# A change to a kernel

A Trainium2 kernel in Tile for eight cores. Each change is traced through the code before it is run; then its result is given, and at the end why.

## The inputs

From the reference program:

~~~python
D_MODEL = 1024
BATCH = 1
SEQ = 1024
DEPTH = 1
MEM_LEN = 256
FOX_HEAD_DIM = 64
FOX_WIDTH = D_MODEL // 2
FOX_HEADS = FOX_WIDTH // FOX_HEAD_DIM
HGRN_KDIM = 128
HGRN_VDIM = 128
HGRN_WIDTH = D_MODEL - FOX_WIDTH
HGRN_HEADS = HGRN_WIDTH // HGRN_VDIM
IN_COLS = 3 * FOX_WIDTH + FOX_HEADS + 4 * HGRN_WIDTH
XATTN_HEADS = 4
XATTN_HEAD_DIM = D_MODEL // XATTN_HEADS
D_FF = 2816
CONV_WIDTH = 3
Q_BLOCK = 128
HGRN_CHUNK = 64
LN_EPS = 1e-5
RMS_EPS = 1e-6
ALPHA = (2.0 * DEPTH) ** 0.25
BETA = (8.0 * DEPTH) ** -0.25
kernel_name = 'hymba_fox_hgrn2_convffn_deepnorm'
_drawn_inputs = setup_float32
def setup_float32(seed: int = 0) -> dict:
    key = jax.random.key(0)
    ks = jax.random.split(key, 24)
    f32 = jnp.float32
    nrm = lambda k, shp, s: jax.random.normal(k, shp, f32) * s
    d_is = D_MODEL ** -0.5
    col_scale = jnp.concatenate([
        jnp.ones((2 * FOX_WIDTH,), f32), jnp.full((FOX_WIDTH,), BETA, f32),
        jnp.ones((FOX_HEADS + 2 * HGRN_WIDTH,), f32), jnp.full((HGRN_WIDTH,), BETA, f32),
        jnp.ones((HGRN_WIDTH,), f32)])
    kv_scale = jnp.concatenate([jnp.ones((D_MODEL,), f32), jnp.full((D_MODEL,), BETA, f32)])
    return {
        'x': nrm(ks[0], (BATCH, SEQ, D_MODEL), 1.0),
        'mem': nrm(ks[1], (BATCH, MEM_LEN, D_MODEL), 1.0),
        'w_in': nrm(ks[2], (DEPTH, D_MODEL, IN_COLS), d_is) * col_scale,
        'b_fox_f': jax.random.uniform(ks[3], (DEPTH, FOX_HEADS), f32, 1.0, 4.0),
        'hgrn_lb_logits': nrm(ks[4], (DEPTH + 1, HGRN_WIDTH), 0.5),
        'hgrn_norm_g': 1.0 + nrm(ks[5], (DEPTH, HGRN_WIDTH), 0.02),
        'w_out': nrm(ks[6], (DEPTH, D_MODEL, D_MODEL), d_is * BETA),
        'ln1_g': 1.0 + nrm(ks[7], (DEPTH, D_MODEL), 0.02),
        'ln1_b': nrm(ks[8], (DEPTH, D_MODEL), 0.02),
        'xa_wq': nrm(ks[9], (DEPTH, D_MODEL, D_MODEL), d_is),
        'xa_wkv': nrm(ks[10], (DEPTH, D_MODEL, 2 * D_MODEL), d_is) * kv_scale,
        'xa_wo': nrm(ks[11], (DEPTH, D_MODEL, D_MODEL), d_is * BETA),
        'ln2_g': 1.0 + nrm(ks[12], (DEPTH, D_MODEL), 0.02),
        'ln2_b': nrm(ks[13], (DEPTH, D_MODEL), 0.02),
        'ffn_w_up': nrm(ks[14], (DEPTH, D_MODEL, 2 * D_FF), d_is),
        'ffn_conv_w': nrm(ks[15], (DEPTH, CONV_WIDTH, 2 * D_FF), CONV_WIDTH ** -0.5),
        'ffn_conv_b': nrm(ks[16], (DEPTH, 2 * D_FF), 0.02),
        'ffn_w_down': nrm(ks[17], (DEPTH, D_FF, D_MODEL), D_FF ** -0.5 * BETA),
        'ln3_g': 1.0 + nrm(ks[18], (DEPTH, D_MODEL), 0.02),
        'ln3_b': nrm(ks[19], (DEPTH, D_MODEL), 0.02),
    }
def setup_float32(seed=0):
    import zlib
    import numpy as np
    out = dict(_drawn_inputs(seed))
    spreads = {}
    factors = {'hgrn_norm_g': 21.463,
     'ln1_g': 2.74,
     'ln1_b': 2.898,
     'ln2_g': 2.772,
     'ffn_conv_b': 6.77,
     'ln3_g': 8.447,
     'ln3_b': 8.259,
     'ln2_b': 6.306}
    for name, (base, spread) in spreads.items():
        noise = np.random.default_rng([zlib.crc32(name.encode()), seed]).standard_normal(out[name].shape)
        drawn = base * np.exp(spread * noise) if base else spread * noise
        out[name] = __import__('jax').numpy.asarray(drawn.astype(out[name].dtype))
    for name, factor in factors.items():
        out[name] = (out[name] * factor).astype(out[name].dtype)
    return out
def setup_inputs():
    return {k: jnp.asarray(v).astype(jnp.bfloat16) for k, v in setup_float32(0).items()}
~~~

## The kernel

This version passes the check below. Parts that the changes do not touch are left out, as marked.

~~~python
import math
import ml_dtypes
import numpy as np
from concourse import bass, mybir
from concourse.replica_groups import PhysicalAddress, get_dma_mask_from_physical, logical_to_physical_core_id
F = mybir.dt.float32
B = mybir.dt.bfloat16
U16 = mybir.dt.uint16
ACT = mybir.ActivationFunctionType
ALU = mybir.AluOpType
AX = mybir.AxisListType
ALPHA = 2.0 ** 0.25
NEG = -1.0e30
GROUPS = [list(range(8))]
NT = 130
DEPTH = 4
LAG = 8
def input_shard_spec():
    return {}
def _consts():
    i = np.arange(128)
    ident = np.eye(128)
# ... lines 23 to 29 left out
    cf = np.concatenate([tri, np.ones((128, 128)), flags], axis=1)
# ... lines 31 to 37 left out
def kernel(tc, ins, outs):
# ... lines 39 to 51 left out
    vp = nc.vector.partition_id()
    tp = nc.tensor.partition_id()
    V, S, G, T = nc.vector, nc.scalar, nc.gpsimd, nc.tensor
    ET = mybir.EngineType
# ... lines 56 to 58 left out
    def load(out_ap, in_ap):
        d = nc.sync.dma_start(out=out_ap, in_=in_ap)
        if len(bulk) >= DEPTH:
            tc.add_manual_dep(getattr(d, "ins", d), getattr(bulk[-DEPTH], "ins", bulk[-DEPTH]).name, sync_dep, reason="pace loads")
        bulk.append(d)
        return d
    with (
        tc.sbuf_pool(name="pers", bufs=1) as P,
        tc.psum_pool(name="psum", bufs=1) as PS,
        tc.manual_schedule(engines=eng),
    ):
        turn = {}
        def ring(tag, n):
            i = turn.get(tag, 0)
            turn[tag] = i + 1
            return f"{tag}_{i % n}"
        def b1(shape, dtype=F, name="b1"):
            return PS.tile(shape, dtype, name=name, tag=ring("b1", 4), bufs=1)
        def s2(shape, dtype=F, name="s2"):
            return PS.tile(shape, dtype, name=name, tag=ring("s2", 2), bufs=1)
        def warm(n):
            wt = b1([128, 512], name="wt")
            for _ in range(n):
                T.matmul(wt[:], lhsT=ident, rhs=wsrc[:], start=True, stop=True)
        S.preload_act_table_set("sigmoid_and_others")
        cb = P.tile([128, 640], B, name="cb")
        cf = P.tile([128, 272], F, name="cf")
        cu = P.tile([128, 4, 128], U16, name="cu")
        xT = P.tile([128, 8, 1026], B, name="xT", tag="xT")
        kvR = P.tile([128, 8, 512], B, name="kvR")
        sinR = P.tile([128, 8, 128], B, name="sinR")
        foxR = P.tile([64, 8, NT], B, name="foxR")
        hgR = P.tile([128, 8, NT], B, name="hgR")
        prh = P.tile([128, 3], F, name="prh")
        prm = P.tile([128, 32], F, name="prm")
        cvw = P.tile([128, 4, 44], F, name="cvw")
        onesN = P.tile([128, 128], B, name="onesN")
        onesV = P.tile([128, 128], B, name="onesV")
        eps6 = P.tile([128, 1], F, name="eps6")
        eps5 = P.tile([128, 1], F, name="eps5")
        qz = P.tile([128, 72], B, name="qz")
        xraw = P.tile([128, 8, 1024], B, name="xraw", tag="wup0")
        ident = cb[:, 0:128]
        cm_qk, cm_kq = cb[:, 128:256], cb[:, 256:384]
        aI_hi, aI_lo = cb[:, 384:512], cb[:, 512:640]
        tri_f, ones_f = cf[:, 0:128], cf[:, 128:256]
        wm = {}
        def wmat(name):
            wm[name] = P.tile([128, 8, 1024], B, name=name, tag="wm", bufs=3)
            return wm[name]
        A_cm = tc.sbuf_pool(name="stA", bufs=1, side="left")
        A = A_cm.__enter__()
        A1_cm = tc.sbuf_pool(name="stA1", bufs=1, side="right")
        A1 = A1_cm.__enter__()
        whg = A1.tile([128, 4, 8, 128], B, name="whg")
        wqk = A1.tile([128, 8, 128], B, name="wqk")
        wvf = A1.tile([128, 8, 65], B, name="wvf")
        wkv = A1.tile([128, 8, 256], B, name="wkv")
        memr = A1.tile([128, 2, 1024], B, name="memr")
        bfx = A.tile([128, 1], B, name="bfx")
        pinA = A.tile([3, 128], B, name="pinA")
        pinB = A.tile([32, 128], B, name="pinB")
        cwr = A.tile([44, 4, 128], B, name="cwr")
        def ldx(t):
            nc.sync.dma_start(out=xraw[:, t, :], in_=x_d[t * 128:(t + 1) * 128, :])
        def ldhg(s):
            nc.sync.dma_start(out=whg[:, s], in_=win[:, :, bass.ds(1544 + s * 512 + sph * 128, 128)])
# ... lines 126 to 155 left out
        def ldup(w, c0, n, dep=None, ks=range(8)):
            for k in ks:
                d = load(w[:, k, :, 0:n * 128], wup_d[:, k, :, c0 * 128:(c0 + n) * 128])
                if dep is not None and k == ks[0]:
                    tc.add_manual_dep(getattr(d, "ins", d), getattr(dep, "ins", dep).name, sync_dep, reason="exchange first")
        wsrc = P.tile([128, 512], B, name="wsrc")
        G.memset(wsrc[:], 0.0)
        G.memset(xT[:, :, 0:2], 0.0)
        rst = A.tile([128, 512], F, name="rst")
        G.memset(rst[:], 1.0)
        G.memset(rst[:].rearrange("p (c l) -> p c l", l=128)[:, :, 0:1], 0.0)
        qa = A.tile([128, 1024], B, name="qa")
        ka = A.tile([128, 1024], B, name="ka")
# ... lines 169 to 172 left out
        va = A.tile([128, 8, 128], B, name="va")
# ... lines 174 to 179 left out
        qe = A.tile([128, 4, 512], B, name="qe")
        ke = A.tile([128, 4, 512], B, name="ke")
        G.memset(qe[:], 0.0)
        G.memset(ke[:], 0.0)
        foxS = A.tile([64, 8, NT], B, name="foxS")
# ... lines 185 to 194 left out
        wup = [P.tile([128, 8, 2, 512], B, name="wup0", tag="wup0")]
# ... lines 196 to 198 left out
        pp = s2([128, 3], B, name="pp")
        T.transpose(pp[:], pinA[:], ident[0:3, 0:3])
        V.tensor_copy(prh[:], pp[:])
        dlb = A.tile([128, 1], F, name="dlb")
        oml = A.tile([128, 1], F, name="oml")
# ... lines 204 to 208 left out
        sg = A.tile([128, 512], F, name="sg", tag="fa")
        S.activation(sg[:], zp[:], ACT.Sigmoid, scale=-1.0)
        kk = A.tile([128, 512], F, name="kk")
        V.tensor_scalar(kk[:], sg[:], oml[:], None, op0=ALU.mult)
        kkb = A.tile([128, 512], B, name="kkb")
# ... lines 214 to 217 left out
        sgg = A.tile([128, 512], F, name="sgg", tag="fb")
        S.activation(sgg[:], gp[:], ACT.Sigmoid)
        S.preload_act_table_set("natural_log_exp_and_others")
        logf = A.tile([128, 512], F, name="logf", tag="fc")
        S.activation(logf[:], kk[:], ACT.Ln, bias=1.0, scale=-1.0)
        gate = A.tile([128, 512], B, name="gate")
        V.scalar_tensor_tensor(gate[:], gp[:], prh[:, 2:3], sgg[:], op0=ALU.mult, op1=ALU.mult)
        xf = A.tile([128, 8], F, name="xf")
        for hh in range(2):
# ... lines 227 to 233 left out
        ab = A.tile([128, 8], F, name="ab")
        V.scalar_tensor_tensor(ab[:], xf[:], -1.0, xf[:], op0=ALU.mult, op1=ALU.max)
        e8 = A.tile([128, 8], F, name="e8")
        S.activation(e8[:], ab[:], ACT.Exp, scale=-1.0)
        l8 = A.tile([128, 8], F, name="l8")
        S.activation(l8[:], e8[:], ACT.Ln, bias=1.0)
        cum = A.tile([128, 512], F, name="cum")
        V.tensor_tensor_scan(cum[:], rst[:], logf[:], 0.0, op0=ALU.mult, op1=ALU.add)
        lf = A.tile([128, 8], F, name="lf")
        V.scalar_tensor_tensor(lf[:], xf[:], 0.0, l8[:], op0=ALU.min, op1=ALU.subtract)
        lfi = A.tile([128, 8], F, name="lfi")
        V.tensor_tensor_scan(lfi[:], ones_f[:, 0:8], lf[:], 0.0, op0=ALU.mult, op1=ALU.add)
        lfx = A.tile([128, 8], F, name="lfx")
        V.tensor_tensor(lfx[:], lfi[:], lf[:], op=ALU.subtract)
        ev = A.tile([128, 6, 512], F, name="ev")
        ee = A.tile([128, 8, 512], B, name="ee")
        dl = A.tile([128, 4], F, name="dl")
        c4 = cum[:].rearrange("p (c l) -> p c l", l=128)
        def level(li, h, E1):
            cv = cum[:].rearrange("p (n s h) -> p n s h", s=2, h=h)
            dv = ev[:, li, :].rearrange("p (n s h) -> p n s h", s=2, h=h)
            nb = 512 // (2 * h)
            bnd = cv[:, :, 0, h - 1:h].to_broadcast([128, nb, h])
            E1.tensor_tensor(dv[:, :, 0, :], bnd, cv[:, :, 0, :], op=ALU.subtract)
            E1.tensor_tensor(dv[:, :, 1, :], cv[:, :, 1, :], bnd, op=ALU.subtract)
        G.tensor_tensor(ev[:, 5, :].rearrange("p (c l) -> p c l", l=128), c4[:, :, 127:128].to_broadcast([128, 4, 128]), c4, op=ALU.subtract)
        S.activation(dl[:], c4[:, :, 127], ACT.Exp)
        for li, h in enumerate((64, 32, 16, 8)):
            level(li, h, G)
        for hh in range(2):
# ... lines 264 to 267 left out
            if hh == 0:
# ... lines 269 to 271 left out
                nsp = A.tile([128, 3, 8], B, name="nsp")
                nc_ = A.tile([128, 8], F, name="nc_")
                V.tensor_scalar(nc_[:], pcs[:], -1.0, None, op0=ALU.mult)
                V.tensor_copy(nsp[:, 0, :], nc_[:])
                r1 = A.tile([128, 8], F, name="r1")
# ... lines 277 to 282 left out
        for hh in range(2):
# ... lines 284 to 288 left out
        dv = ev[:, 4, :].rearrange("p (n h) -> p n h", h=8)
        G.tensor_tensor(dv, cv, cv[:, :, 3:4].to_broadcast([128, 64, 8]), op=ALU.subtract)
        G.tensor_scalar(ev[:, 4, :], ev[:, 4, :], 80.0, -80.0, op0=ALU.min, op1=ALU.max)
        mx = A.tile([128, 8], F, name="mx")
        msp = A.tile([128, 2, 8], B, name="msp")
        def rowmax(i):
            n = (i + 1) * 128
            sc = s2([128, 1024], name="sc")
            for c0 in range(0, n, 512):
                c1 = min(n, c0 + 512)
                T.matmul(sc[:, c0:c1], lhsT=qa[0:67, i * 128:n], rhs=ka[0:67, c0:c1], start=True, stop=c1 != n)
            T.matmul(sc[:, n - 128:n], lhsT=ident, rhs=cm_qk, start=False, stop=True)
            V.tensor_reduce(mx[:, i:i + 1], sc[:, 0:n], axis=AX.X, op=ALU.max, negate=True)
        def maxrow(g):
            q4 = slice(g * 4, g * 4 + 4)
            V.tensor_copy(msp[:, 0, q4], mx[:, q4])
            V.tensor_tensor(msp[:, 1, q4], mx[:, q4], msp[:, 0, q4], op=ALU.subtract)
        def maxrow_t(g):
            pr = b1([2, 512], name="pr2")
            for j in range(4):
                T.matmul(pr[:, j * 128:(j + 1) * 128], lhsT=msp[:, :, g * 4 + j], rhs=ident, start=True, stop=True)
            S.copy(qa[96:98, g * 512:(g + 1) * 512], pr[:])
        phv = b1([128, 4, 128], name="phv")
        def vproj(i):
            for k in range(8):
                T.matmul(phv[:, i, :], lhsT=xT[:, k, bass.ds(th + i * 128, 128)], rhs=whg[:, 2, k, :], start=(k == 0), stop=(k == 7))
# ... lines 315 to 318 left out
        kd = A.tile([128, 512], B, name="kd", tag="kd")
# ... lines 320 to 322 left out
        hv = A.tile([128, 4, 128], B, name="hv")
# ... lines 324 to 326 left out
        for c in range(4):
            T.transpose(pk[:, c, :], kd[:, c * 128:(c + 1) * 128], ident)
        kdT = A.tile([128, 4, 128], B, name="kdT")
        V.tensor_copy(kdT[:], pk[:])
        for li in range(2):
            S.activation(ee[:, li, :], ev[:, li, :], ACT.Exp)
        phq = b1([128, 512], name="phq")
        for k in range(8):
            T.matmul(phq[:], lhsT=whg[:, 0, k, :], rhs=xT[:, k, bass.ds(th, 512)], start=(k == 0), stop=(k == 7))
        hq = A.tile([128, 512], B, name="hq")
        S.copy(hq[:], phq[:])
        rowmax(3)
        maxrow(0)
        pu = b1([128, 4, 128], name="pu")
        for c in range(4):
            T.matmul(pu[:, c, :], lhsT=kdT[:, c, :], rhs=hv[:, c, :], start=True, stop=True)
        st = A.tile([128, 4, 128], F, name="st")
# ... lines 344 to 346 left out
        sout = A.tile([128, 128], B, name="sout")
        V.tensor_copy(sout[:], st[:, 3, :])
        with tc.collective(replica_groups=GROUPS, shared_outs=[kvR[:], sinR[:], foxR[:], hgR[:]], sems=4) as cc:
            i_s = cc.remote_dma_broadcast_einops(sinR[:], sout[:], remote_sem=cc.sems[1], repeat="R p f -> S p R f")
            for li in range(2, 4):
                S.activation(ee[:, li, :], ev[:, li, :], ACT.Exp)
            maxrow_t(0)
            rowmax(4)
            rowmax(5)
            S.activation(ee[:, 4, :], ev[:, 4, :], ACT.Exp)
            S.activation(ee[:, 5, :], ev[:, 4, :], ACT.Exp, scale=-1.0)
            def v4(a, s, h):
                return a.rearrange("p (n s h) -> p n s h", s=2, h=h)[:, :, s, :]
            qb = A.tile([128, 512], B, name="qb")
            kb = A.tile([128, 512], B, name="kb")
            qd = A.tile([128, 512], B, name="qd")
            def kmul(li, h):
                G.tensor_tensor(v4(ke[:, li, :], 0, h), v4(kkb[:], 0, h), v4(ee[:, li, :], 0, h), op=ALU.mult)
            def qmul(li, h):
                G.tensor_tensor(v4(qe[:, li, :], 1, h), v4(hq[:], 1, h), v4(ee[:, li, :], 1, h), op=ALU.mult)
            kmul(0, 64)
            kmul(1, 32)
            qmul(0, 64)
            qmul(1, 32)
            kmul(2, 16)
            qmul(2, 16)
            kmul(3, 8)
            qmul(3, 8)
            G.tensor_tensor(qb[:], hq[:], ee[:, 4, :], op=ALU.mult)
            G.tensor_tensor(kb[:], kkb[:], ee[:, 5, :], op=ALU.mult)
            pTs = {}
            foxdone = []
            def score(qh, kt):
                q0 = qh * 512
                pT = A.tile([128, 512], B, name="pT", tag="pT", bufs=12)
                pTs[qh, kt] = pT
                lo = max(q0, kt * 128)
                w = q0 + 512 - lo
                ps = b1([128, 512], name="ps")
                diag = kt * 128 >= q0
                T.matmul(ps[:, 0:w], lhsT=ka[0:98, kt * 128:(kt + 1) * 128], rhs=qa[0:98, lo:lo + w], start=True, stop=not diag)
                if diag:
                    T.matmul(ps[:, 0:128], lhsT=ident, rhs=cm_kq, start=False, stop=True)
                S.activation(pT[:, lo - q0:512], ps[:, 0:w], ACT.Exp)
            pfs = {}
            def pvmul(qh, k0, k1):
                q0 = qh * 512
                nk = 4 * (qh + 1)
                if k0 == 0:
                    pfs[qh] = s2([128, 512], name="pf")
                pf = pfs[qh]
                for kt in range(k0, k1):
                    lo = max(q0, kt * 128)
                    T.matmul(pf[:, lo - q0:512], lhsT=va[:, kt, :], rhs=pTs[qh, kt][:, lo - q0:512], start=(kt == 0), stop=(kt == nk - 1))
            def pvnorm(qh):
                pf = pfs[qh]
                rc = A.tile([64, 512], F, name="rc", tag="fa" if qh == 0 else "fc")
                S.activation(rc[:], pf[64:128, :], ACT.Ln)
                S.activation(rc[:], rc[:], ACT.Exp, scale=-1.0)
                return rc
            def foxout(qh, rc):
                pf = pfs[qh]
                rv = rc[:].rearrange("p (a b) -> p a b", b=128)
                pfv = pf[0:64, :].rearrange("p (a b) -> p a b", b=128)
                V.tensor_tensor(foxS[:, qh * 4:qh * 4 + 4, 2:NT], pfv, rv, op=ALU.mult)
                nx = 4 if qh == 0 else 3
                fd = V.tensor_tensor(foxS[:, qh * 4 + 1:qh * 4 + 1 + nx, 0:2], pfv[:, 0:nx, 126:128], rv[:, 0:nx, 126:128], op=ALU.mult)
                foxdone.append(fd)
            for kt in range(4):
                score(0, kt)
            S.activation(ee[:, 6, :], cum[:], ACT.Exp)
            rowmax(6)
            rowmax(7)
            maxrow(1)
            G.tensor_tensor(qd[:], hq[:], ee[:, 6, :], op=ALU.mult)
            sT = A.tile([128, 4, 128], B, name="sT")
            pl0 = b1([128, 4, 128], name="pl0")
            for c in range(4):
# ... lines 425 to 431 left out
                T.matmul(pl0[:, c, :], lhsT=wsrc[:, 0:128], rhs=wsrc[:, 0:128], start=False, stop=True)
            S.copy(sT[:], pl0[:])
            pvmul(0, 0, 4)
            maxrow_t(1)
            rc0 = pvnorm(0)
            cc.wait_inc(cc.sems[1], i_s, acquire=[sinR[:]])
            g0 = A.tile([128, 128], F, name="g0")
            V.tensor_scalar(g0[:], sinR[:, bass.ds((vp // 2) * 2, 1), :].rearrange("p a f -> p (a f)"), cf[:, bass.ds(264 + vp, 1)], None, op0=ALU.mult)
            stb = A.tile([128, 4, 128], B, name="stb")
            V.tensor_copy(stb[:, 0, :], g0[:])
            dp = A.tile([128, 4], F, name="dp")
            V.tensor_tensor_scan(dp[:], dl[:], rst[:, 0:1].to_broadcast([128, 4]), 1.0, op0=ALU.mult, op1=ALU.add)
            for c in range(1, 4):
                V.scalar_tensor_tensor(stb[:, c, :], g0[:], dp[:, c - 1:c], st[:, c - 1, :], op0=ALU.mult, op1=ALU.add)
            def hscore(li, lh, rh):
                pl = b1([128, 4, 128], name="pl")
                for c in range(4):
                    cs = slice(c * 128, (c + 1) * 128)
                    T.matmul(pl[:, c, :], lhsT=lh[:, cs], rhs=rh[:, cs], start=True, stop=True)
                V.copy_predicated(sT[:], cu[:, li - 1:li, :].to_broadcast([128, 4, 128]), pl[:])
# ... lines 452 to 454 left out
            for kt in range(4):
# ... lines 456 to 464 left out
            sq = A.tile([128, 512], B, name="sq", tag="kd")
# ... lines 466 to 472 left out
            lr = A.tile([128, 512], F, name="lr", tag="fb")
# ... lines 474 to 477 left out
            hgS = A.tile([128, 8, NT], B, name="hgS")
# ... lines 479 to 488 left out
            memT = A1.tile([128, 8, 256], B, name="memT")
            for m in range(2):
                ptm = b1([128, 8, 128], B, name="ptm")
                for k in range(8):
                    T.transpose(ptm[:, k, :], memr[:, m, k * 128:(k + 1) * 128], ident)
                (V.tensor_copy if m == 0 else S.copy)(memT[:, :, m * 128:(m + 1) * 128], ptm[:])
            warm(3)
            kvs = A.tile([128, 512], B, name="kvs")
            pkv = b1([128, 512], name="pkv")
            for k in range(8):
                T.matmul(pkv[:, 0:256], lhsT=wkv[:, k, 0:128], rhs=memT[:, k, :], start=(k == 0), stop=(k == 7))
            for m in range(2):
                for k in range(8):
                    T.matmul(pkv[:, 256 + m * 128:384 + m * 128], lhsT=memT[:, k, m * 128:(m + 1) * 128], rhs=wkv[:, k, 128:256], start=(k == 0), stop=(k == 7))
            S.copy(kvs[:], pkv[:])
            i_kv = cc.remote_dma_broadcast_einops(kvR[:], kvs[:], remote_sem=cc.sems[0], repeat="R p f -> S p R f")
            A1_cm.__exit__(None, None, None)
            E_cm = tc.sbuf_pool(name="stE", bufs=1, side="right", reuse_waits="tile")
            E = E_cm.__enter__()
            pp = s2([128, 32], B, name="pp2")
            T.transpose(pp[:], pinB[:], ident[0:32, 0:32])
            V.tensor_copy(prm[:], pp[:])
            pc = s2([128, 4, 44], B, name="pc")
            for c in range(4):
                T.transpose(pc[:, c, :], cwr[:, c, :], ident[0:44, 0:44])
            V.tensor_copy(cvw[:], pc[:])
            cc.wait_inc(cc.sems[0], i_kv, acquire=[kvR[:]])
            cc.wait_inc(cc.sems[2], i_f, acquire=[foxR[:]])
            cc.wait_inc(cc.sems[3], i_h, acquire=[hgR[:]])
        A_cm.__exit__(None, None, None)
        with tc.sbuf_pool(name="stF", bufs=1, side="left", reuse_waits="tile") as R:
            ldup(wup[0], 0, 4, foxdone[-1], range(4, 8))
            for c0 in (4, 10, 16):
                w = (E if c0 == 10 else R).tile([128, 8, 2, 768], B, name=f"wup{c0}")
# ... lines 523 to 530 left out
            g3 = E.tile([128, 1024], B, name="g3")
            b3 = E.tile([128, 1024], B, name="b3")
            nc.sync.dma_start(out=g3[:], in_=ins["ln3_g"][0:1, :].to_broadcast([128, 1024]))
            nc.sync.dma_start(out=b3[:], in_=ins["ln3_b"][0:1, :].to_broadcast([128, 1024]))
            xo = R.tile([128, 8, NT], B, name="xo", tag="xo")
            V.tensor_copy(xo[:], xT[:, :, bass.ds(vp * 128, NT)])
            mixT = R.tile([128, 8, NT], B, name="mixT", tag="mx")
# ... lines 538 to 545 left out
            BK = ((0, 3), (3, 6), (6, 7), (7, 8))
            def ln_t(w, rhs, resid, gcol, bcol, name, flag=None):
                pre = R.tile([128, 8, 2, NT], B, name="pre", tag="pre")
                res = R.tile([128, 8, NT], B, name=name)
                pst = s2([128, 2, NT], name="pst")
                def stats(lo, hi):
                    for k in range(lo, hi):
                        T.matmul(pst[:], lhsT=onesN[:], rhs=pre[:, k], start=(k == 0), stop=(k == 7))
                for gi, (lo, hi) in enumerate(BK):
                    py = b1([128, 3, NT], name="py")
                    for n in range(lo, hi):
                        for k in range(8):
                            T.matmul(py[:, n - lo, :], lhsT=w[:, k, n * 128:(n + 1) * 128], rhs=rhs[k], start=(k == 0), stop=(k == 7))
                    V.scalar_tensor_tensor(pre[:, lo:hi, 0, :], resid[:, lo:hi, :], ALPHA, py[:, 0:hi - lo, :], op0=ALU.mult, op1=ALU.add)
                    S.activation(pre[:, lo:hi, 1, :], pre[:, lo:hi, 0, :], ACT.Square)
                    if gi:
                        stats(*BK[gi - 1])
                stats(*BK[-1])
                warm(10)
                msq = R.tile([128, NT], F, name="msq", tag="msq")
                S.activation(msq[:], pst[:, 0, :], ACT.Square)
                mb = R.tile([128, 1, NT], B, name="mb", tag="mb")
                S.copy(mb[:, 0, :], pst[:, 0, :])
                var = R.tile([128, NT], F, name="var", tag="var")
                V.tensor_tensor(var[:], pst[:, 1, :], msq[:], op=ALU.subtract)
                rs = R.tile([128, 1, NT], B, name="rs", tag="rs")
                S.activation(var[:], var[:], ACT.Ln, bias=eps5[:])
                S.activation(rs[:, 0, :], var[:], ACT.Exp, scale=-0.5)
                p0 = pre[:, :, 0, :]
                t1 = R.tile([128, 8, NT], B, name="t1", tag="t1")
                V.tensor_tensor(t1[:], p0, mb[:].to_broadcast([128, 8, NT]), op=ALU.subtract)
                def aff(j, e):
                    g, b = prm[:, gcol + j:gcol + j + 1], prm[:, bcol + j:bcol + j + 1]
                    if e is S:
                        S.activation(res[:, j, :], t1[:, j, :], ACT.Identity, scale=g, bias=b)
                    else:
                        e.tensor_scalar(res[:, j, :], t1[:, j, :], g, b, op0=ALU.mult, op1=ALU.add)
                for h4 in range(2):
                    c = slice(h4 * 4, h4 * 4 + 4)
                    V.tensor_tensor(t1[:, c], t1[:, c], rs[:].to_broadcast([128, 4, NT]), op=ALU.mult)
                    for j, e in zip(range(h4 * 4, h4 * 4 + 4), (V, S, V, G)):
                        aff(j, e)
                    if flag is not None:
                        V.tensor_scalar(res[:, c, 0:2], res[:, c, 0:2], flag, None, op0=ALU.mult)
                return res
            x1 = ln_t(wm["w_out"], mix, xo, 0, 8, "x1")
            qT = R.tile([128, 8, NT], B, name="qT", tag="xo")
            lgs = [b1([128, 2, 256], name=f"lg{a}") for a in range(2)]
            def qproj(lo, hi):
                py = s2([128, 4, 256], name="pyq")
                for n in range(lo, hi):
                    for k in range(8):
                        T.matmul(py[:, n - lo, 0:NT], lhsT=wm["wq"][:, k, n * 128:(n + 1) * 128], rhs=x1[:, k, :], start=(k == 0), stop=(k == 7))
                S.copy(qT[:, lo:hi, :], py[:, 0:hi - lo, 0:NT])
            def logits(h):
                for j in range(2):
                    T.matmul(lgs[h // 2][:, h % 2, :], lhsT=qT[:, 2 * h + j, 2:NT], rhs=kvR[:, 2 * h + j, 0:256], start=(j == 0), stop=(j == 1))
            nm = R.tile([128, 4], F, name="nm")
            pe = R.tile([128, 4, 256], B, name="pe")
            sm = R.tile([128, 4], F, name="sm")
            nz = R.tile([8, 1], F, name="nz")
            pez = R.tile([8, 256], B, name="pez")
            sz = R.tile([8, 1], F, name="sz")
            pTx = R.tile([128, 8, NT], B, name="pTx")
            def smax(a):
                hs = slice(2 * a, 2 * a + 2)
                V.tensor_reduce(nm[:, hs], lgs[a][:], axis=AX.X, op=ALU.max, negate=True)
                V.tensor_scalar(nm[:, hs], nm[:, hs], 1.0 / 16.0, None, op0=ALU.mult)
                for h in (2 * a, 2 * a + 1):
                    S.activation(pe[:, h, :], lgs[a][:, h % 2, :], ACT.Exp, bias=nm[:, h:h + 1], scale=1.0 / 16.0, accum_out=sm[:, h:h + 1])
            def snorm(a):
                hs = slice(2 * a, 2 * a + 2)
                V.reciprocal(sm[:, hs], sm[:, hs])
                for h in (2 * a, 2 * a + 1):
                    V.tensor_scalar(pe[:, h, :], pe[:, h, :], sm[:, h:h + 1], None, op0=ALU.mult)
            def ptrans(a):
                ptx = b1([128, 4, 128], B, name="ptx")
                for h in range(2):
                    for j in range(2):
                        T.transpose(ptx[:, 2 * h + j, :], pe[:, 2 * a + h, j * 128:(j + 1) * 128], ident)
                V.tensor_copy(pTx[:, 4 * a:4 * a + 4, 2:NT], ptx[:])
# ... lines 627 to 630 left out
            qproj(6, 8)
            smax(0)
# ... lines 633 to 640 left out
            V.tensor_reduce(nz[:], lz[:], axis=AX.X, op=ALU.max, negate=True)
            V.tensor_scalar(nz[:], nz[:], 1.0 / 16.0, None, op0=ALU.mult)
            S.activation(pez[:], lz[:], ACT.Exp, bias=nz[:], scale=1.0 / 16.0, accum_out=sz[:])
            snorm(0)
            ptrans(0)
# ... lines 646 to 648 left out
            ptz = b1([128, 2, 8], B, name="ptz")
# ... lines 650 to 652 left out
            ptrans(1)
            oT = R.tile([128, 8, NT], B, name="oT", tag="mx")
# ... lines 655 to 660 left out
            x2 = ln_t(wm["wo"], [oT[:, k, :] for k in range(8)], x1, 16, 24, "x2", cf[:, bass.ds(256 + vp, 1)])
            S.preload_act_table_set("silu_and_others")
            hT = R.tile([128, 22, 128], B, name="hT")
# ... lines 664 to 666 left out
            pd = s2([128, 1024], name="pd")
            def down(ci, hs=(0, 1)):
                for hh in hs:
                    T.matmul(pd[:, hh * 512:hh * 512 + 512], lhsT=hT[:, ci, :], rhs=wdn[ci][:, hh * 512:hh * 512 + 512], start=False, stop=(ci == 21))
            def gact(ci, cvo):
                sl = R.tile([128, 128], B, name="sl", tag=ring("sl", 3), bufs=1)
                S.activation(sl[:], cvo[1][:], ACT.Silu)
                G.tensor_tensor(hT[:, ci, :], cvo[0][:], sl[:], op=ALU.mult)
            prev = None
            for ci, (w, i) in enumerate(ups):
# ... lines 677 to 680 left out
                if ci == 0:
                    for hh in range(2):
                        for j in range(4):
                            c = slice((hh * 4 + j) * 128, (hh * 4 + j + 1) * 128)
                            T.matmul(pd[:, c], lhsT=x2[:, hh * 4 + j, 2:NT], rhs=aI_hi, start=(j == 0), stop=False)
                            T.matmul(pd[:, c], lhsT=x2[:, hh * 4 + j, 2:NT], rhs=aI_lo, start=False, stop=False)
# ... lines 687 to 689 left out
                for s in range(2):
                    ch = s * 22 + ci
                    ta = R.tile([128, 128], F, name="ta", tag=ring("ta", 4), bufs=1)
                    S.activation(ta[:], pu[:, s, 0:128], ACT.Identity, scale=cvw[:, 0, ch:ch + 1], bias=cvw[:, 3, ch:ch + 1])
                    tas.append(ta)
                for s in range(2):
                    ch = s * 22 + ci
                    ta = tas[s]
                    tb = R.tile([128, 128], F, name="tb", tag=ring("tb", 4), bufs=1)
                    tcv = R.tile([128, 128], B, name="tcv", tag=ring("tcv", 4), bufs=1)
# ... lines 700 to 714 left out
            bs = R.tile([128, 2, 6], F, name="bs")
            for hh in range(2):
                V.bn_stats(bs[:, hh, :], pd[:, hh * 512:hh * 512 + 512])
            mv = R.tile([128, 2], F, name="mv")
            V.bn_aggr(mv[:], bs[:])
            rs3 = R.tile([128, 1], F, name="rs3")
            S.activation(rs3[:], mv[:, 1:2], ACT.Ln, bias=eps5[:])
            S.activation(rs3[:], rs3[:], ACT.Exp, scale=-0.5)
            y1 = R.tile([128, 1024], F, name="y1", tag="pre")
            yo = R.tile([128, 1024], B, name="yo", tag="t1")
            every = P.tile([128, 8, 1024], B, name="every", tag="xT")
            for hh in range(2):
                c = slice(hh * 512, hh * 512 + 512)
                V.scalar_tensor_tensor(y1[:, c], pd[:, c], mv[:, 0:1], g3[:, c], op0=ALU.subtract, op1=ALU.mult)
                V.scalar_tensor_tensor(yo[:, c], y1[:, c], rs3[:], b3[:, c], op0=ALU.mult, op1=ALU.add)
            with tc.collective(replica_groups=GROUPS, shared_outs=[every[:]], sems=2) as cc:
                for arm in tc.SwitchCoreId([ET.Pool]):
# ... lines 732 to 742 left out
                    if me == 0:
                        cc.wait_entry_barrier(synchronizes=[])
                        for hh in range(2):
                            cc.wait_inc(cc.sems[hh], total, acquire=[every[:, 1:8, hh * 512:hh * 512 + 512]])
            ov = out[0].rearrange("(r p) n -> p r n", p=128)
            with tc.If(sp == 0):
# ... lines 749 to 751 left out
                for hh in range(2):
                    c = slice(hh * 512, hh * 512 + 512)
# ... lines 754 to 756 left out
~~~

## The check

Each version is built for the chip and then run in the instruction-level simulator with its race detector on. The run must end, and the outputs must be finite and agree with the reference within bounds. A version can fail by a data race, a semaphore race, a deadlock, NaN or inf, wrong values, a read of memory that it has not written, or a refusal by the build. The simulator fills memory that was never written with NaN and refuses most reads of bytes that still belong to an earlier tile. Tile gives a tile its slot at its first write; tiles of one tag take their slots in the order in which the code first writes them, while other ready work may be reordered; a deadlock over slots is found when the kernel is built.

## Change 1, to the kernel above

~~~diff
--- before.py
+++ after.py
@@ -288,7 +288,6 @@
         cv = cum[:].rearrange("p (n h) -> p n h", h=8)
         dv = ev[:, 4, :].rearrange("p (n h) -> p n h", h=8)
         G.tensor_tensor(dv, cv, cv[:, :, 3:4].to_broadcast([128, 64, 8]), op=ALU.subtract)
-        G.tensor_scalar(ev[:, 4, :], ev[:, 4, :], 80.0, -80.0, op0=ALU.min, op1=ALU.max)
         mx = A.tile([128, 8], F, name="mx")
         msp = A.tile([128, 2, 8], B, name="msp")
         def rowmax(i):
@@ -326,17 +325,20 @@
         pk = b1([128, 4, 128], B, name="pk")
         for c in range(4):
             T.transpose(pk[:, c, :], kd[:, c * 128:(c + 1) * 128], ident)
+        rowmax(3)
         kdT = A.tile([128, 4, 128], B, name="kdT")
         V.tensor_copy(kdT[:], pk[:])
         for li in range(2):
             S.activation(ee[:, li, :], ev[:, li, :], ACT.Exp)
+        maxrow(0)
+        V.tensor_scalar(ev[:, 4, :], ev[:, 4, :], 80.0, -80.0, op0=ALU.min, op1=ALU.max)
         phq = b1([128, 512], name="phq")
         for k in range(8):
             T.matmul(phq[:], lhsT=whg[:, 0, k, :], rhs=xT[:, k, bass.ds(th, 512)], start=(k == 0), stop=(k == 7))
         hq = A.tile([128, 512], B, name="hq")
         S.copy(hq[:], phq[:])
-        rowmax(3)
-        maxrow(0)
+        for li in range(2, 4):
+            S.activation(ee[:, li, :], ev[:, li, :], ACT.Exp)
         pu = b1([128, 4, 128], name="pu")
         for c in range(4):
             T.matmul(pu[:, c, :], lhsT=kdT[:, c, :], rhs=hv[:, c, :], start=True, stop=True)
@@ -346,34 +348,37 @@
             V.scalar_tensor_tensor(st[:, c, :], st[:, c - 1, :], dl[:, c:c + 1], pu[:, c, :], op0=ALU.mult, op1=ALU.add)
         sout = A.tile([128, 128], B, name="sout")
         V.tensor_copy(sout[:], st[:, 3, :])
+        def v4(a, s, h):
+            return a.rearrange("p (n s h) -> p n s h", s=2, h=h)[:, :, s, :]
+        qb = A.tile([128, 512], B, name="qb")
+        kb = A.tile([128, 512], B, name="kb")
+        qd = A.tile([128, 512], B, name="qd")
+        def kmul(li, h):
+            G.tensor_tensor(v4(ke[:, li, :], 0, h), v4(kkb[:], 0, h), v4(ee[:, li, :], 0, h), op=ALU.mult)
+        def qmul(li, h):
+            G.tensor_tensor(v4(qe[:, li, :], 1, h), v4(hq[:], 1, h), v4(ee[:, li, :], 1, h), op=ALU.mult)
+        kmul(0, 64)
+        kmul(1, 32)
+        qmul(0, 64)
+        qmul(1, 32)
+        kmul(2, 16)
+        qmul(2, 16)
         with tc.collective(replica_groups=GROUPS, shared_outs=[kvR[:], sinR[:], foxR[:], hgR[:]], sems=4) as cc:
             i_s = cc.remote_dma_broadcast_einops(sinR[:], sout[:], remote_sem=cc.sems[1], repeat="R p f -> S p R f")
-            for li in range(2, 4):
-                S.activation(ee[:, li, :], ev[:, li, :], ACT.Exp)
+            kmul(3, 8)
+            qmul(3, 8)
+            rowmax(4)
+            pp = b1([128, 32], B, name="pp2")
+            T.transpose(pp[:], pinB[:], ident[0:32, 0:32])
+            pc = b1([128, 4, 44], B, name="pc")
+            for c in range(4):
+                T.transpose(pc[:, c, :], cwr[:, c, :], ident[0:44, 0:44])
+            S.copy(prm[:], pp[:])
+            S.copy(cvw[:], pc[:])
             maxrow_t(0)
-            rowmax(4)
             rowmax(5)
             S.activation(ee[:, 4, :], ev[:, 4, :], ACT.Exp)
             S.activation(ee[:, 5, :], ev[:, 4, :], ACT.Exp, scale=-1.0)
-            def v4(a, s, h):
-                return a.rearrange("p (n s h) -> p n s h", s=2, h=h)[:, :, s, :]
-            qb = A.tile([128, 512], B, name="qb")
-            kb = A.tile([128, 512], B, name="kb")
-            qd = A.tile([128, 512], B, name="qd")
-            def kmul(li, h):
-                G.tensor_tensor(v4(ke[:, li, :], 0, h), v4(kkb[:], 0, h), v4(ee[:, li, :], 0, h), op=ALU.mult)
-            def qmul(li, h):
-                G.tensor_tensor(v4(qe[:, li, :], 1, h), v4(hq[:], 1, h), v4(ee[:, li, :], 1, h), op=ALU.mult)
-            kmul(0, 64)
-            kmul(1, 32)
-            qmul(0, 64)
-            qmul(1, 32)
-            kmul(2, 16)
-            qmul(2, 16)
-            kmul(3, 8)
-            qmul(3, 8)
-            G.tensor_tensor(qb[:], hq[:], ee[:, 4, :], op=ALU.mult)
-            G.tensor_tensor(kb[:], kkb[:], ee[:, 5, :], op=ALU.mult)
             pTs = {}
             foxdone = []
             def score(qh, kt):
@@ -414,11 +419,24 @@
                 foxdone.append(fd)
             for kt in range(4):
                 score(0, kt)
-            S.activation(ee[:, 6, :], cum[:], ACT.Exp)
+            memT = A1.tile([128, 8, 256], B, name="memT")
+            ptms = []
+            for m in range(2):
+                ptm = b1([128, 8, 128], B, name="ptm")
+                for k in range(8):
+                    T.transpose(ptm[:, k, :], memr[:, m, k * 128:(k + 1) * 128], ident)
+                ptms.append(ptm)
+            for m in range(2):
+                S.copy(memT[:, :, m * 128:(m + 1) * 128], ptms[m][:])
             rowmax(6)
+            kvs = A.tile([128, 512], B, name="kvs")
+            pkv = b1([128, 512], name="pkv")
+            for k in range(8):
+                T.matmul(pkv[:, 0:256], lhsT=wkv[:, k, 0:128], rhs=memT[:, k, :], start=(k == 0), stop=(k == 7))
             rowmax(7)
             maxrow(1)
-            G.tensor_tensor(qd[:], hq[:], ee[:, 6, :], op=ALU.mult)
+            V.tensor_tensor(qb[:], hq[:], ee[:, 4, :], op=ALU.mult)
+            V.tensor_tensor(kb[:], kkb[:], ee[:, 5, :], op=ALU.mult)
             sT = A.tile([128, 4, 128], B, name="sT")
             pl0 = b1([128, 4, 128], name="pl0")
             for c in range(4):
@@ -431,9 +449,19 @@
                         T.matmul(pl0[o:o + h, c, o + h:o + 2 * h], lhsT=ke[:, li, g:g + h], rhs=qe[:, li, g + h:g + 2 * h], start=False, stop=False)
                 T.matmul(pl0[:, c, :], lhsT=wsrc[:, 0:128], rhs=wsrc[:, 0:128], start=False, stop=True)
             S.copy(sT[:], pl0[:])
+            maxrow_t(1)
             pvmul(0, 0, 4)
-            maxrow_t(1)
+            for m in range(2):
+                for k in range(8):
+                    T.matmul(pkv[:, 256 + m * 128:384 + m * 128], lhsT=memT[:, k, m * 128:(m + 1) * 128], rhs=wkv[:, k, 128:256], start=(k == 0), stop=(k == 7))
+            V.tensor_copy(kvs[:], pkv[:])
+            i_kv = cc.remote_dma_broadcast_einops(kvR[:], kvs[:], remote_sem=cc.sems[0], repeat="R p f -> S p R f")
+            A1_cm.__exit__(None, None, None)
+            E_cm = tc.sbuf_pool(name="stE", bufs=1, side="right", reuse_waits="tile")
+            E = E_cm.__enter__()
             rc0 = pvnorm(0)
+            S.activation(ee[:, 6, :], cum[:], ACT.Exp)
+            G.tensor_tensor(qd[:], hq[:], ee[:, 6, :], op=ALU.mult)
             cc.wait_inc(cc.sems[1], i_s, acquire=[sinR[:]])
             g0 = A.tile([128, 128], F, name="g0")
             V.tensor_scalar(g0[:], sinR[:, bass.ds((vp // 2) * 2, 1), :].rearrange("p a f -> p (a f)"), cf[:, bass.ds(264 + vp, 1)], None, op0=ALU.mult)
@@ -486,32 +514,6 @@
             foxout(1, rc1)
             i_h = cc.remote_dma_broadcast_einops(hgR[:], hgS[:], remote_sem=cc.sems[3], rearrange="R p S f -> S p R f")
             i_f = cc.remote_dma_broadcast_einops(foxR[:], foxS[:], remote_sem=cc.sems[2], rearrange="R p S f -> S p R f")
-            memT = A1.tile([128, 8, 256], B, name="memT")
-            for m in range(2):
-                ptm = b1([128, 8, 128], B, name="ptm")
-                for k in range(8):
-                    T.transpose(ptm[:, k, :], memr[:, m, k * 128:(k + 1) * 128], ident)
-                (V.tensor_copy if m == 0 else S.copy)(memT[:, :, m * 128:(m + 1) * 128], ptm[:])
-            warm(3)
-            kvs = A.tile([128, 512], B, name="kvs")
-            pkv = b1([128, 512], name="pkv")
-            for k in range(8):
-                T.matmul(pkv[:, 0:256], lhsT=wkv[:, k, 0:128], rhs=memT[:, k, :], start=(k == 0), stop=(k == 7))
-            for m in range(2):
-                for k in range(8):
-                    T.matmul(pkv[:, 256 + m * 128:384 + m * 128], lhsT=memT[:, k, m * 128:(m + 1) * 128], rhs=wkv[:, k, 128:256], start=(k == 0), stop=(k == 7))
-            S.copy(kvs[:], pkv[:])
-            i_kv = cc.remote_dma_broadcast_einops(kvR[:], kvs[:], remote_sem=cc.sems[0], repeat="R p f -> S p R f")
-            A1_cm.__exit__(None, None, None)
-            E_cm = tc.sbuf_pool(name="stE", bufs=1, side="right", reuse_waits="tile")
-            E = E_cm.__enter__()
-            pp = s2([128, 32], B, name="pp2")
-            T.transpose(pp[:], pinB[:], ident[0:32, 0:32])
-            V.tensor_copy(prm[:], pp[:])
-            pc = s2([128, 4, 44], B, name="pc")
-            for c in range(4):
-                T.transpose(pc[:, c, :], cwr[:, c, :], ident[0:44, 0:44])
-            V.tensor_copy(cvw[:], pc[:])
             cc.wait_inc(cc.sems[0], i_kv, acquire=[kvR[:]])
             cc.wait_inc(cc.sems[2], i_f, acquire=[foxR[:]])
             cc.wait_inc(cc.sems[3], i_h, acquire=[hgR[:]])
@@ -577,17 +579,22 @@
                 def aff(j, e):
                     g, b = prm[:, gcol + j:gcol + j + 1], prm[:, bcol + j:bcol + j + 1]
                     if e is S:
-                        S.activation(res[:, j, :], t1[:, j, :], ACT.Identity, scale=g, bias=b)
+                        S.activation(res[:, j, h0:], t1[:, j, h0:], ACT.Identity, scale=g, bias=b)
                     else:
-                        e.tensor_scalar(res[:, j, :], t1[:, j, :], g, b, op0=ALU.mult, op1=ALU.add)
+                        e.tensor_scalar(res[:, j, h0:], t1[:, j, h0:], g, b, op0=ALU.mult, op1=ALU.add)
+                h0 = 0 if flag is None else 2
                 for h4 in range(2):
                     c = slice(h4 * 4, h4 * 4 + 4)
                     V.tensor_tensor(t1[:, c], t1[:, c], rs[:].to_broadcast([128, 4, NT]), op=ALU.mult)
-                    for j, e in zip(range(h4 * 4, h4 * 4 + 4), (V, S, V, G)):
-                        aff(j, e)
-                    if flag is not None:
-                        V.tensor_scalar(res[:, c, 0:2], res[:, c, 0:2], flag, None, op0=ALU.mult)
+                if flag is not None:
+                    G.tensor_tensor(res[:, :, 0:2], t1[:, :, 0:2], flag[:, 0, :].to_broadcast([128, 8, 2]), op=ALU.mult)
+                for j, e in ((0, S), (1, G), (4, V), (2, S), (5, V), (3, G), (6, V), (7, V)):
+                    aff(j, e)
+                if flag is not None:
+                    G.tensor_tensor(res[:, :, 0:2], res[:, :, 0:2], flag[:, 1, :].to_broadcast([128, 8, 2]), op=ALU.add)
                 return res
+            gbh = R.tile([128, 2, 8, 1], F, name="gbh")
+            V.tensor_scalar(gbh[:].rearrange("p a b c -> p (a b c)"), prm[:, 16:32], cf[:, bass.ds(256 + vp, 1)], None, op0=ALU.mult)
             x1 = ln_t(wm["w_out"], mix, xo, 0, 8, "x1")
             qT = R.tile([128, 8, NT], B, name="qT", tag="xo")
             lgs = [b1([128, 2, 256], name=f"lg{a}") for a in range(2)]
@@ -596,7 +603,7 @@
                 for n in range(lo, hi):
                     for k in range(8):
                         T.matmul(py[:, n - lo, 0:NT], lhsT=wm["wq"][:, k, n * 128:(n + 1) * 128], rhs=x1[:, k, :], start=(k == 0), stop=(k == 7))
-                S.copy(qT[:, lo:hi, :], py[:, 0:hi - lo, 0:NT])
+                (V.tensor_copy if lo == 6 else S.copy)(qT[:, lo:hi, :], py[:, 0:hi - lo, 0:NT])
             def logits(h):
                 for j in range(2):
                     T.matmul(lgs[h // 2][:, h % 2, :], lhsT=qT[:, 2 * h + j, 2:NT], rhs=kvR[:, 2 * h + j, 0:256], start=(j == 0), stop=(j == 1))
@@ -618,18 +625,18 @@
                 V.reciprocal(sm[:, hs], sm[:, hs])
                 for h in (2 * a, 2 * a + 1):
                     V.tensor_scalar(pe[:, h, :], pe[:, h, :], sm[:, h:h + 1], None, op0=ALU.mult)
-            def ptrans(a):
+            def ptrans(a, e):
                 ptx = b1([128, 4, 128], B, name="ptx")
                 for h in range(2):
                     for j in range(2):
                         T.transpose(ptx[:, 2 * h + j, :], pe[:, 2 * a + h, j * 128:(j + 1) * 128], ident)
-                V.tensor_copy(pTx[:, 4 * a:4 * a + 4, 2:NT], ptx[:])
+                (S.copy if e is S else V.tensor_copy)(pTx[:, 4 * a:4 * a + 4, 2:NT], ptx[:])
             qproj(0, 4)
             qproj(4, 6)
             logits(0)
             logits(1)
+            smax(0)
             qproj(6, 8)
-            smax(0)
             logits(2)
             logits(3)
             qzv = qz[:].rearrange("p (h r) -> p h r", r=18)[:, :, 0:16].rearrange("p h (j t) -> p h j t", t=8)[:, :, :, 0:2]
@@ -638,19 +645,19 @@
             for n in range(8):
                 T.matmul(lz[:], lhsT=qz[:, n * 8:n * 8 + 8], rhs=kvR[:, n, 0:256], start=(n == 0), stop=(n == 7))
             smax(1)
+            snorm(0)
             V.tensor_reduce(nz[:], lz[:], axis=AX.X, op=ALU.max, negate=True)
             V.tensor_scalar(nz[:], nz[:], 1.0 / 16.0, None, op0=ALU.mult)
             S.activation(pez[:], lz[:], ACT.Exp, bias=nz[:], scale=1.0 / 16.0, accum_out=sz[:])
-            snorm(0)
-            ptrans(0)
+            ptrans(0, S)
             snorm(1)
             V.reciprocal(sz[:], sz[:])
             V.tensor_scalar(pez[:], pez[:], sz[:], None, op0=ALU.mult)
+            ptrans(1, V)
             ptz = b1([128, 2, 8], B, name="ptz")
             for j in range(2):
                 T.transpose(ptz[:, j, :], pez[:, j * 128:(j + 1) * 128], ident[0:8, 0:8])
             V.tensor_copy(pTx[:].rearrange("p (h j) t -> p j h t", j=2)[:, :, :, 0:2], ptz[:].rearrange("p j (h t) -> p j h t", t=2))
-            ptrans(1)
             oT = R.tile([128, 8, NT], B, name="oT", tag="mx")
             for lo, hi in ((0, 2), (2, 4), (4, 6), (6, 8)):
                 py = b1([128, 2, NT], name="pyo")
@@ -658,18 +665,18 @@
                     for j in range(2):
                         T.matmul(py[:, n - lo, :], lhsT=kvR[:, n, 256 + j * 128:384 + j * 128], rhs=pTx[:, (n // 2) * 2 + j, :], start=(j == 0), stop=(j == 1))
                 (V.tensor_copy if lo % 4 else S.copy)(oT[:, lo:hi, :], py[:])
-            x2 = ln_t(wm["wo"], [oT[:, k, :] for k in range(8)], x1, 16, 24, "x2", cf[:, bass.ds(256 + vp, 1)])
+            x2 = ln_t(wm["wo"], [oT[:, k, :] for k in range(8)], x1, 16, 24, "x2", gbh)
             S.preload_act_table_set("silu_and_others")
             hT = R.tile([128, 22, 128], B, name="hT")
             ups = []
             for w, n in zip(wup, (4, 6, 6, 6)):
                 ups += [(w, i) for i in range(n)]
-            pd = s2([128, 1024], name="pd")
+            pds = [s2([128, 512], name=f"pd{a}") for a in range(2)]
             def down(ci, hs=(0, 1)):
                 for hh in hs:
-                    T.matmul(pd[:, hh * 512:hh * 512 + 512], lhsT=hT[:, ci, :], rhs=wdn[ci][:, hh * 512:hh * 512 + 512], start=False, stop=(ci == 21))
+                    T.matmul(pds[hh][:], lhsT=hT[:, ci, :], rhs=wdn[ci][:, hh * 512:hh * 512 + 512], start=False, stop=(ci == 21))
             def gact(ci, cvo):
-                sl = R.tile([128, 128], B, name="sl", tag=ring("sl", 3), bufs=1)
+                sl = R.tile([128, 128], B, name="sl", tag=ring("sl", 2), bufs=1)
                 S.activation(sl[:], cvo[1][:], ACT.Silu)
                 G.tensor_tensor(hT[:, ci, :], cvo[0][:], sl[:], op=ALU.mult)
             prev = None
@@ -681,9 +688,9 @@
                 if ci == 0:
                     for hh in range(2):
                         for j in range(4):
-                            c = slice((hh * 4 + j) * 128, (hh * 4 + j + 1) * 128)
-                            T.matmul(pd[:, c], lhsT=x2[:, hh * 4 + j, 2:NT], rhs=aI_hi, start=(j == 0), stop=False)
-                            T.matmul(pd[:, c], lhsT=x2[:, hh * 4 + j, 2:NT], rhs=aI_lo, start=False, stop=False)
+                            c = slice(j * 128, (j + 1) * 128)
+                            T.matmul(pds[hh][:, c], lhsT=x2[:, hh * 4 + j, 2:NT], rhs=aI_hi, start=(j == 0), stop=False)
+                            T.matmul(pds[hh][:, c], lhsT=x2[:, hh * 4 + j, 2:NT], rhs=aI_lo, start=False, stop=False)
                 if ci >= LAG:
                     down(ci - LAG)
                 cvo, tas = [], []
@@ -714,7 +721,7 @@
                 down(ci, (1,))
             bs = R.tile([128, 2, 6], F, name="bs")
             for hh in range(2):
-                V.bn_stats(bs[:, hh, :], pd[:, hh * 512:hh * 512 + 512])
+                V.bn_stats(bs[:, hh, :], pds[hh][:])
             mv = R.tile([128, 2], F, name="mv")
             V.bn_aggr(mv[:], bs[:])
             rs3 = R.tile([128, 1], F, name="rs3")
@@ -725,7 +732,7 @@
             every = P.tile([128, 8, 1024], B, name="every", tag="xT")
             for hh in range(2):
                 c = slice(hh * 512, hh * 512 + 512)
-                V.scalar_tensor_tensor(y1[:, c], pd[:, c], mv[:, 0:1], g3[:, c], op0=ALU.subtract, op1=ALU.mult)
+                V.scalar_tensor_tensor(y1[:, c], pds[hh][:], mv[:, 0:1], g3[:, c], op0=ALU.subtract, op1=ALU.mult)
                 V.scalar_tensor_tensor(yo[:, c], y1[:, c], rs3[:], b3[:, c], op0=ALU.mult, op1=ALU.add)
             with tc.collective(replica_groups=GROUPS, shared_outs=[every[:]], sems=2) as cc:
                 for arm in tc.SwitchCoreId([ET.Pool]):
@@ -749,7 +756,5 @@
                 for hh in range(2):
                     c = slice(hh * 512, hh * 512 + 512)
                     nc.sync.dma_start(out=ov[:, 0, c], in_=yo[:, c])
-                for hh in range(2):
-                    c = slice(hh * 512, hh * 512 + 512)
                     nc.sync.dma_start(out=ov[:, 1:8, c], in_=every[:, 1:8, c])
         E_cm.__exit__(None, None, None)
~~~

### Trace

1. The hunks in order.
 - The clamp of `ev[:, 4, :]` leaves G and becomes a V instruction after `maxrow(0)`.
 - `rowmax(3)` (s2 ring) moves before the `kdT` copy.
 - The exps of `ee` levels 2 and 3 move before `pu`. `kmul`/`qmul` 0 to 2 move before the collective.
 - `pp2` and `pc` move from s2 to b1, are evacuated by S, and sit between `rowmax(4)` and `maxrow_t(0)`.
 - `memT` and `pkv` move into the score phase. `qb`/`kb` go to V. `i_kv`, the A1 exit and the E entry move before `pvnorm(0)`. `ee[:, 6]` and `qd` come later, and `warm(3)` goes.
 - `ln_t` writes halo columns 0:2 through a new `gbh` and reorders `aff`.
 - `qproj(6,8)` evacuates on V. `smax(0)`, `snorm(0)` and `ptrans` are reordered, with one evacuation on S.
 - `pd` splits into `pds[0]` and `pds[1]`. Ring `sl` goes from 3 to 2.
 - The output DMAs are interleaved per half.

2. Clamp. Is any reader ahead of it? G writes `dv` in `ev[:, 4, :]`, V clamps the same access pattern in place, and S reads it in `S.activation(ee[:, 4, :], ev[:, 4, :], ACT.Exp)` after `rowmax(5)`. All three touch one tile, so Tile adds the waits G→V→S. Input and output patterns are identical, so the overlap hazard of the two-port mode does not arise. The omitted lines 315-326 build `kd`, `hv` and `pk`; their text is not available.

3. `mx` for `maxrow(0)`. It reads `mx[:, 0:4]`; column 3 comes from `rowmax(3)`, now earlier than before. Columns 0 to 2 come from omitted calls, and in the old text `rowmax(3)` and `maxrow(0)` followed all of those lines. Lines 324-326 lie above the new position too, and the `pk` transposes follow them, so nothing omitted is crossed.

4. Level products. `kmul(2,16)` needs `ee[:, 2]`, `kkb` and the `ke` memset; `qmul` needs `hq`. In code order: `S.copy(hq)`, the exps for li 2 and 3, then the G products. `ev` 0 to 3 are G writes from `level`. Queue cycle? G waits S, S waits the PE's `phq`, and the PE's `rowmax(3)` before it waits for an s2 slot that an earlier V reduce frees. V's clamp waits only for an earlier G instruction. No edge returns.

5. b1 ring, four slots. From `phv` call it n: `pk` n+1, `phq` n+2, `pu` n+3, `pp2` n+4, `pc` n+5, `pr2` n+6, four `ps` n+7 to n+10, `ptm` n+11 and n+12, `pkv` n+13, `pl0` n+14, `pr2` n+15. (This takes the omitted lines between them to allocate nothing further; an extra allocation would rotate the names.) First trips: `pp2` takes `phv`'s slot, freed by the `hv` evacuation; `pc` takes `pk`'s, freed by the `kdT` copy. Middle: `ptm` n+11 takes `ps` n+7's, freed by its Exp. Last: the second `pr2` takes n+11's, freed by `S.copy(memT...)`, which precedes `S.copy(sT...)` and the `maxrow_t(1)` copy on S.

6. `pkv` is the long-lived one. Its slot is wanted again at n+17. After it come `pl0` and `pr2`, then the second batch of `pkv` matmuls and `V.tensor_copy(kvs[:], pkv[:])`. Only n+14 and n+15 lie between, fewer than four, so nothing needs its slot before the copy. The PE waits for `memT` from S, and S waits only for `ptm` and the scores. No cycle.

7. `pkv` bits. The first group covers columns 0:256 and stops at k=7. The later groups at 256 and 384 use `start=True`, which the Trainium skill's PSUM page says clears bits over the 2 KiB bank and leaves the data. The first group is complete, and each later group ends before the next starts. The sums survive.

8. s2 ring, two slots. The removed `pp2` and `pc` change parity only. `pf` for qh 0 still follows `rowmax(7)`, and the predecessor in its own slot is `rowmax(6)`, reduced on V. `pds[0]` and `pds[1]` fill both slots; one previously held `pst` of the second `ln_t`, last read by the `mb` and `var` instructions that `x2` depends on. Does the loop ask s2 for more? Lines 677-680 allocate `pu` and are left out. `pu[:, s, 0:128]` with NT-wide halves needs 2·130·4 = 1040 bytes and fits b1, but which ring serves it is not printed.

9. `pds` arithmetic. 512·4 = 2048 bytes, one bank each. For each hh, j=0 has `start=True` at columns 0:128 and clears the bank; j=1..3 overwrite on clear bits and the `aI_lo` matmul adds. `down(ci)` adds 512 columns into `pds[hh]`, `stop` at 21. `bn_stats` and the normalisation read `pds[hh]` with `g3[:, c]` unchanged.

10. A1 exit. Which A1 tiles are read after it? `memT`, `wkv` and `memr` are read by matmuls printed above it. `whg[:, 0]` feeds `phq`, `whg[:, 2]` feeds `vproj`. Lines 452-488 lie after the new exit and are not fully printed; the printed ones use A tiles (`sT`, `hgS`, `rc`). `pinB` and `cwr` are in A, still open. E is opened after A1's exit and before A's exit, as before, so the peaks keep their form.

11. Collective. `i_kv` uses `cc.sems[0]`, `i_s` `cc.sems[1]`; no increment is shared. Can `i_kv` before the `sems[1]` wait block all cores? `kvs` comes from memory weights and V, with no remote input, so every core sends before waiting. `kvR` is read only after `wait_inc(cc.sems[0]...)`.

12. `gbh`. Shape [128,2,8,1] flattens to 16 columns, equal to `prm[:, 16:32]`: gains in half 0, biases in half 1, matching gcol 16 and bcol 24. `prm` is written by `S.copy(prm[:], pp[:])` long before. Halo: t1·(g·f) + b·f equals the old (t1·g+b)·f, with one extra bf16 rounding. `flag[:, 0, :]` is [128,8,1], broadcast to [128,8,2]; G touches SBUF only. `aff` covers j = 0,1,4,2,5,3,6,7, all eight, columns 2:; when `flag` is None, `h0` is 0 and all columns are written.

13. Attention. b1: `lgs` i and i+1, `ptx` for a=1 and `ptz` follow and swap order. Whichever slots of `lgs` they take, both `smax` exps precede them. `smax(0)` needs logits 0 and 1, that is `qT` blocks 0 to 3, written by `qproj(0,4)`. Block 6:8 from V is written before `logits(3)`. `pTx` columns 2: come from `ptrans`, 0:2 from `ptz`.

14. Remaining places. `sl` with two slots makes S wait for G's product two earlier; G waits on nothing later. Space: `sl` gives back 256 bytes, `gbh` takes 64. Output: `yo` and `every` halves go to disjoint `ov` regions, after the acquire.

15. No printed line fails. The riskiest new access is the long-held `pkv` in the b1 ring together with the early A1 exit; `V.tensor_copy(kvs[:], pkv[:])` and the matmuls printed before `A1_cm.__exit__` close both. The residue is unprinted lines that might use an A1 tile late or another s2 slot. The forecast is a pass.

Verdict before the run: it passes the check (chance of passing: 81 in 100).

### Result

The version passed the check.

## Why change 1 passed

A near version deadlocked:

~~~text
concourse.bass_interp.DeadlockException: Deadlock detected!
Tile pr2_640 (needed by I-641, InstMatmult from kernel.py::308) is waiting for a slot of tag 'b1_0' of pool 'psum' (bufs=1); all of that tag's slots are held by pp2_614.
If the tiles on a line above must be live at the same time, raise bufs= for their tag or give some of them another tag.
Core 0, ins I-642, InstMatmult from kernel.py::308 deadlocked waiting for instruction I-641, InstMatmult from kernel.py::308 to start in instruction I-642
Core 0, ins I-643, InstMatmult from kernel.py::308 deadlocked waiting for instruction I-641, InstMatmult from kernel.py::308 to start in instruction I-643
[cut]
~~~

From that version to this one:

~~~diff
--- before.py
+++ after.py
@@ -374,11 +374,6 @@
             for c in range(4):
                 T.transpose(pc[:, c, :], cwr[:, c, :], ident[0:44, 0:44])
-            memT = A1.tile([128, 8, 256], B, name="memT")
-            ptms = []
-            for m in range(2):
-                ptm = b1([128, 8, 128], B, name="ptm")
-                for k in range(8):
-                    T.transpose(ptm[:, k, :], memr[:, m, k * 128:(k + 1) * 128], ident)
-                ptms.append(ptm)
+            S.copy(prm[:], pp[:])
+            S.copy(cvw[:], pc[:])
             maxrow_t(0)
             rowmax(5)
@@ -425,4 +420,11 @@
             for kt in range(4):
                 score(0, kt)
+            memT = A1.tile([128, 8, 256], B, name="memT")
+            ptms = []
+            for m in range(2):
+                ptm = b1([128, 8, 128], B, name="ptm")
+                for k in range(8):
+                    T.transpose(ptm[:, k, :], memr[:, m, k * 128:(k + 1) * 128], ident)
+                ptms.append(ptm)
             for m in range(2):
                 S.copy(memT[:, :, m * 128:(m + 1) * 128], ptms[m][:])
@@ -479,6 +481,4 @@
             hscore(4, kb, qb)
             foxout(0, rc0)
-            V.tensor_copy(prm[:], pp[:])
-            V.tensor_copy(cvw[:], pc[:])
             for kt in range(4):
                 score(1, kt)
~~~

The easiest place to break is the four-slot `b1` ring around `pp2` and `pc`, which this change moves there. Each name has `bufs=1`, so the fourth allocation after a tile's own needs that tile's last reader to have run.

In the near version the order is `pp2`, `pc`, two `ptm`, then `pr2` from `maxrow_t(0)`. `pr2` is four allocations after `pp2` and wants its slot. The message says so: `pr2_640` waits for `b1_0`, held by `pp2_614`. The only reader, `V.tensor_copy(prm[:], pp[:])`, stood after `hscore(4, kb, qb)` and `foxout(0, rc0)`. Likely V's earlier work there needed matmuls queued behind I-641; the message is cut before it prints that side.

The passing version puts `S.copy(prm[:], pp[:])` and `S.copy(cvw[:], pc[:])` right after the transposes. It also moves the `ptm` pair behind the four `score(0, kt)` calls. Then `pr2` is only two after `pp2`, and the slot's next tenant is the second `ps`, whose wait ends with that early copy. Leaving the `ptm` pair early would probably also block a later `ps`, as their copies follow the scores (not run).

The rule, slot reuse after the last reader with a build-time deadlock, comes from the code's `bufs=1`, the section on the check and the message.

On a chip. No chip run of this version is shown, and a pass in the simulator leaves that open.

The trace in hindsight. Step 5 comes nearest: its ring count holds, and the message's `b1_0` for `pp2` agrees with four slots. It follows the slots of `phv`, `pk`, `ps` and `ptm`, but never names who takes the slots of `pp2` and `pc` or the two `S.copy` lines that free them. That is the risk the near version hit; step 15 ranks `pkv` first instead.

Step 8 is false: "The removed `pp2` and `pc` change parity only". Two allocations fewer in a ring of two leave parity unchanged.

Steps 3, 5, 8 and 10 lean on left-out lines; the pass shows that no extra allocation, other `s2` user or late A1 reader there does harm in this build, not that there is none.

To carry over. When a change moves PSUM tiles into a rotating tag ring, find for each one the next allocation of the same slot, and check that its last reader is issued before that allocation and does not depend on matmuls queued behind it.
